# A change to a kernel

A Trainium2 kernel in raw Bass. Each change is traced through the code before it is run; then its result is given, and at the end why.

## The inputs

From the reference program:

~~~python
D_MODEL = 1024
BATCH = 1
SEQ = 1024
DEPTH = 2
DEC_BATCH = 8
DEC_SEQ = 16
PAST_LEN = 128
CHUNK = 64
N_HEADS = 16
HEAD_DIM = D_MODEL // N_HEADS
N_A_LAYERS = DEPTH // 2
N_B_LAYERS = DEPTH - N_A_LAYERS
BAND_CHUNKS = 8
BAND_PAST = BAND_CHUNKS * CHUNK
REL_CLIP = 128
N_REL = 2 * REL_CLIP + 1
D_FF = ((8 * D_MODEL // 3 + 255) // 256) * 256
Q_BLOCK = 128
EPS = 1e-6
NEG_INF = -1e30
kernel_name = "fox_yoco_chunkband_stream_step"
_drawn_inputs = setup_inputs
def setup_inputs(seed: int = 0) -> dict:
    key = jax.random.key(seed)
    ks = jax.random.split(key, 24)
    f32 = jnp.float32
    d_in = D_MODEL ** -0.5
    b_len = min(BAND_PAST, PAST_LEN)
    nrm = lambda k, shape, s: jax.random.normal(k, shape, f32) * s
    return {
        "x_prompt": nrm(ks[0], (BATCH, SEQ, D_MODEL), 1.0),
        "x_sample": nrm(ks[1], (DEC_BATCH, DEC_SEQ, D_MODEL), 1.0),
        "cache_a_k": nrm(ks[2], (N_A_LAYERS, DEC_BATCH, PAST_LEN, N_HEADS, HEAD_DIM), 1.0),
        "cache_a_v": nrm(ks[3], (N_A_LAYERS, DEC_BATCH, PAST_LEN, N_HEADS, HEAD_DIM), 1.0),
        "cache_a_logf": jax.nn.log_sigmoid(3.0 + nrm(ks[4], (N_A_LAYERS, DEC_BATCH, PAST_LEN, N_HEADS), 1.0)),
        "cache_b_k": nrm(ks[5], (DEC_BATCH, b_len, N_HEADS, HEAD_DIM), 1.0),
        "cache_b_v": nrm(ks[6], (DEC_BATCH, b_len, N_HEADS, HEAD_DIM), 1.0),
        "g_attn": 1.0 + nrm(ks[7], (DEPTH, D_MODEL), 0.02),
        "w_a_in": nrm(ks[8], (N_A_LAYERS, D_MODEL, 3 * D_MODEL + N_HEADS), d_in),
        "b_a_f": 3.0 + nrm(ks[9], (N_A_LAYERS, N_HEADS), 0.5),
        "w_a_out": nrm(ks[10], (N_A_LAYERS, D_MODEL, D_MODEL), d_in),
        "w_b_q": nrm(ks[11], (N_B_LAYERS, D_MODEL, D_MODEL), d_in),
        "rel_bias": nrm(ks[12], (N_B_LAYERS, N_HEADS, N_REL), 0.5),
        "w_b_out": nrm(ks[13], (N_B_LAYERS, D_MODEL, D_MODEL), d_in),
        "g_kv": 1.0 + nrm(ks[14], (D_MODEL,), 0.02),
        "w_kv": nrm(ks[15], (D_MODEL, 2 * D_MODEL), d_in),
        "g_ffn": 1.0 + nrm(ks[16], (DEPTH, D_MODEL), 0.02),
        "w_gate_up": nrm(ks[17], (DEPTH, D_MODEL, 2 * D_FF), d_in),
        "w_down": nrm(ks[18], (DEPTH, D_FF, D_MODEL), D_FF ** -0.5),
        "g_final": 1.0 + nrm(ks[19], (D_MODEL,), 0.02),
    }
def setup_inputs(seed=0):
    import zlib
    import numpy as np
    out = dict(_drawn_inputs(seed))
    spreads = {}
    factors = {'g_attn': 2.803, 'g_kv': 2.877, 'g_ffn': 2.837, 'g_final': 2.835}
    for name, (base, spread) in spreads.items():
        noise = np.random.default_rng([zlib.crc32(name.encode()), seed]).standard_normal(out[name].shape)
        drawn = base * np.exp(spread * noise) if base else spread * noise
        out[name] = __import__('jax').numpy.asarray(drawn.astype(out[name].dtype))
    for name, factor in factors.items():
        out[name] = (out[name] * factor).astype(out[name].dtype)
    return out
~~~

## The kernel

This version passes the check below. Parts that the changes do not touch are left out, as marked.

~~~python
from contextlib import ExitStack
import math
import concourse.bass as bass
from concourse import mybir
F32 = mybir.dt.float32
F32R = mybir.dt.float32r
ALU = mybir.AluOpType
ACT = mybir.ActivationFunctionType
P = 128
D = 1024
KC = D // P
HEADS = 16
HD = 64
PAIRS = HEADS // 2
QT = 8
NT = QT + 1
TOK = NT * P
STREAMS = 8
NEW = 16
CACHED = 128
KT = QT + STREAMS + 1
DFF = 2816
PIECES = 4
WC = 512
# ... lines 25 to 27 left out
SCALE = HD ** -0.5
# ... lines 29 to 33 left out
SPACE_AT = H_AT + 38656
# ... lines 35 to 37 left out
def wait(eng, sem, count):
    if isinstance(count, int) and count <= 0:
        return
    eng.wait_ge(sem, count)
class Phase:
    def __init__(self, nc, name):
        self.nc, self.name, self.ctx, self.sems = nc, name, ExitStack(), []
    def sem(self, what):
        self.sems.append(self.nc.alloc_semaphore(f"{self.name}_{what}"))
        return self.sems[-1]
    def sb(self, what, shape, dt=F32):
# ... lines 49 to 63 left out
            def _(sp):
                load_gains(sp)
            @block.gpsimd
            def _(pool):
                pool.memset(half[:], -0.5).then_inc(made, 1)
                pool.memset(ident[:], 0.0).then_inc(made, 1)
                pool.wait_ge(made, 2)
                pool.affine_select(out=ident[:], in_=ident[:], compare_op=ALU.not_equal, fill=1.0,
                                   base=0, pattern=[[-1, P]], channel_multiplier=1).then_inc(made, 1)
# ... lines 73 to 81 left out
class Norm:
    def __init__(self, ph, h, ident, half, xh, xl, ptr, x_in=None):
        self.ph, self.h, self.ident, self.half = ph, h, ident, half
        self.xh, self.xl, self.ptr, self.x_in = xh, xl, ptr, x_in
# ... lines 86 to 91 left out
        self.xn_ready, self.turned = ph.sem("xn_ready"), ph.sem("turned")
# ... lines 93 to 123 left out
    def views(self, half, t):
        cols = slice(t * P, (t + 1) * P)
        src = self.ptr[:, half, :].rearrange("p (c n) -> p c n", c=4)
        return self.xh[:, 4 * half:4 * half + 4, cols], self.xl[:, 4 * half:4 * half + 4, cols], src
    def high(self, act, t):
        for half in range(2):
            xh, _, src = self.views(half, t)
            act.wait_ge(self.turned, 2 * t + half + 1)
            act.activation(xh, src, ACT.Copy).then_inc(self.high_ready, 1)
    def low(self, dve, t):
        for half in range(2):
            xh, xl, src = self.views(half, t)
            dve.wait_ge(self.high_ready, 2 * t + half + 1)
            dve.tensor_tensor(xl, src, f32(xh), ALU.subtract).then_inc(self.low_ready, 1)
# ... lines 138 to 142 left out
    return act.activation(high, raw, ACT.Copy, scale=gain[:, c:c + 1])
# ... lines 144 to 147 left out
def product(pe, out, xh, xl, wh, wl, first, last, joined=False):
    pe.matmul(out, xh, wh, start=first, stop=False, skip_group_check=joined)
    pe.matmul(out, xh, wl, start=False, stop=False, skip_group_check=joined)
    return pe.matmul(out, xl, wh, start=False, stop=last, skip_group_check=joined)
class Chunk:
# ... lines 153 to 175 stand in the diff
            per = dmas_of(kind)
            body(Chunk(n, kind, before))
            before = {k: [b + per[k][x] for x, b in enumerate(v)] for k, v in before.items()}
    with Phase(nc, name) as ph:
        xh = ph.sb("xh", [P, KC, TOK], F32R)
        xl = ph.sb("xl", [P, KC, TOK], F32R)
        with Phase(nc, name + "w") as pw:
            wraw = pw.sb("raw", [P, KC, WC])
            wh = pw.sb("h", [P, KC, WC], F32R)
            wl = pw.sb("l", [P, KC, WC], F32R)
            th = pw.sb("th", [P, NTS, WC])
            tl = pw.sb("tl", [P, NTS, WC])
# ... lines 188 to 190 left out
            acc = pw.ps("acc", [P, 3, WC])
            ptr = pw.ps("ptr", [P, 2, WC])
            src = Norm(pw, h, ident, half, xh, xl, ptr, x_in)
            raw_loaded = pw.sem("raw_loaded")
# ... lines 195 to 201 stand in the diff
            t_done, th_done, tl_done = pw.sem("t_done"), pw.sem("th_done"), pw.sem("tl_done")
            t_stored = [pw.sem(f"t_stored{i}") for i in range(NTS)]
            ct = pw.ps("ct", [P, WC])
            c_loaded = [pw.sem(f"c_loaded{i}") for i in range(NCS)]
            c_done, ch_done, cl_done = pw.sem("c_done"), pw.sem("ch_done"), pw.sem("cl_done")
# ... lines 207 to 213 stand in the diff
                    if n:
# ... lines 215 to 221 stand in the diff
                    if between and c == 1:
                        between()
            def chunk_low(dve, n, between=None):
                for c in range(KC):
                    dve.wait_ge(wh_ready, KC * n + c + 1)
# ... lines 227 to 247 stand in the diff
                    here = sum(len(stage_stores(ck.kind, 0, u, None)) for u in range(t % NS, t, NS))
                wait(eng, stored[t % NS], 16 * (before + here))
# ... lines 250 to 260 stand in the diff
            def turned_high(act, ck, t):
                before = ck.before["turns"][0]
                wait(act, t_done, before + t + 1)
                wait_turned_slot(act, ck, t)
# ... lines 265 to 277 stand in the diff
            def turn_cached(pe, ck, t):
                before = ck.before["cturns"][0]
                craw_before = ck.before["craw"][t % NCS]
                pe.wait_ge(c_loaded[t % NCS], 16 * (craw_before + t // NCS + 1))
                wait(pe, cl_done, before + t)
# ... lines 283 to 285 left out
            def cached_high(act, ck, t):
                before = ck.before["cturns"][0]
                wait(act, c_done, before + t + 1)
                before = ck.before["cached"][t % NCS]
                here = sum(len(cached_stores(0, u, None, None)) for u in range(t % NCS, t, NCS))
                wait(act, c_stored[t % NCS], 16 * (before + here))
                act.activation(ch[:, t % NCS, :].bitcast(F32R), ct[:], ACT.Copy).then_inc(ch_done, 1)
            def cached_low(dve, ck, t):
                before = ck.before["cturns"][0]
                wait(dve, ch_done, before + t + 1)
# ... lines 296 to 315 stand in the diff
                    if load_x:
                        load_x(sp, 0, 2)
                    for i in range(PIECES):
                        part = slice(i * KC // PIECES, (i + 1) * KC // PIECES)
                        sp.dma_start(wraw[:, part, :], w_of(0)[:, part, :]).then_inc(piece_loaded[i], 16)
                    if load_x:
                        load_x(sp, 2, NT)
# ... lines 323 to 331 stand in the diff
                    def heads_stored():
                        for i in range(NTS):
                            sp.wait_ge(t_stored[i], 16 * totals["turned"][i])
                        for i in range(NCS):
# ... lines 336 to 342 stand in the diff
                        seen[kind] += 1
# ... lines 344 to 363 stand in the diff
                                cturns += 1
                                sp.wait_ge(cl_done, cturns)
                                for dst, s in cached_stores(i, u, ch[:, u % NCS, :], cl[:, u % NCS, :]):
                                    sp.dma_start(dst, s).then_inc(c_stored[u % NCS], 16)
                                if u + NCS < STREAMS:
                                    sp.dma_start(craw[:, u % NCS, :], cached(i, u + NCS)).then_inc(c_loaded[u % NCS], 16)
                            if kind in ("q", "k"):
                                pending = (kind, i, t)
# ... lines 372 to 380 stand in the diff
                            sp.wait_ge(stored[i], 16 * totals["stage"][i])
                @block.gpsimd
                def _(pool):
                    if gates:
                        gates.pool(pool)
                    for t in range(NT):
                        src.rsqrt(pool, t)
                @block.scalar
                def _(act):
                    src.squares(act, 0)
                    src.squares(act, 1)
# ... lines 392 to 398 stand in the diff
                                if t + 2 < NT:
# ... lines 400 to 415 stand in the diff
                    src.scaled(dve, 1)
# ... lines 417 to 423 stand in the diff
                                if t + 2 < NT:
# ... lines 425 to 431 stand in the diff
                                    after_tile(dve, ck, t - 1, turned_low, cached_low)
                                if t == NT - 1:
# ... lines 434 to 446 stand in the diff
                                if t + 1 < NT:
                                    src.turn(pe, t + 1)
                                src.ready(pe, t)
                            if gates:
                                gates.pe(pe, ck.n, t)
                            multiply(pe, ck.n, t)
                            if first:
                                if t:
                                    after_tile(pe, ck, t - 1, turn_tile, turn_cached)
                                if t == NT - 1:
                                    after_tile(pe, ck, t, turn_tile, turn_cached)
# ... lines 458 to 464 stand in the diff
        self.lf_p, self.lf_s, self.negcum, self.cq = lf_p, lf_s, negcum, cq
        self.wraw = ph.sb("g_wraw", [P, KC, HEADS])
# ... lines 467 to 478 left out
        self.turned, self.past_summed, self.summed = ph.sem("g_turned"), ph.sem("g_past_summed"), ph.sem("g_summed")
# ... lines 480 to 620 left out
    def __init__(self, nc, name, sem, ks_d, qh_d, ql_d, stores, negcum=None, toep=None):
        at = [self.AT]
        def take(what, shape, dt=F32):
# ... lines 624 to 626 left out
        self.sources, self.negcum, self.toep, self.stores = (ks_d, qh_d, ql_d), negcum, toep, 16 * stores
# ... lines 628 to 635 left out
        ks_d, qh_d, ql_d = self.sources
# ... lines 637 to 647 left out
        at = QT * P + x * P
# ... lines 649 to 651 left out
def attention_block(nc, name, ident, ks_d, qh_d, ql_d, v_parts, out_d, sums, next_w, first, cq=None, negcum=None,
# ... lines 653 to 656 left out
    N = HEADS * UH
    GH = 1 + QT // 2
    LT, LV, LO = 3, 5, 6
    TB, PB = 3, 4
    VP = 4
# ... lines 662 to 675 left out
    GROUPS_OF = []
# ... lines 677 to 688 left out
    STEPS = range(-1, N + LO)
# ... lines 690 to 704 left out
        here = range(KT * piece // VP, KT * (piece + 1) // VP)
        out = []
        for at, n, src in v_parts:
# ... lines 708 to 716 left out
        at = [SPACE_AT + 4 * KC * WC]
        def take(what, shape, dt=F32):
# ... lines 719 to 741 left out
        at[0] = first.end
# ... lines 743 to 761 left out
        t_done, th_done, tl_done = ph.sem("t_done"), ph.sem("th_done"), ph.sem("tl_done")
# ... lines 763 to 942 left out
            def _(act):
                def high(n):
                    hd, i = head_of(n), tile_of(n)
                    for j, cnt in parts_of(i):
                        r = round_of[n, j]
                        hi, _ = turned_views(n, j, cnt)
                        act.wait_ge(t_done, r + 1)
                        if pt_free(hd, i) > 0:
                            act.wait_ge(pv_done, pt_free(hd, i))
                        act.activation(hi, turned(n, r, cnt), ACT.Copy).then_inc(th_done, 1)
                def begun(hd):
                    r = begun_round[hd]
                    act.wait_ge(t_done, r + 1)
                    act.activation(half_st[:].rearrange("p (b x) -> p b x", b=STREAMS),
                                   tp[:, r % TB, 0:2 * P].rearrange("p (b u x) -> p b u x", b=STREAMS, u=2)[:, :, 0, :],
                                   ACT.Copy).then_inc(th_done, 1)
                def exp(n):
                    hd, i = head_of(n), tile_of(n)
                    s = n % PB
                    act.wait_ge(max_done, n + 1)
                    act.activation(ring(pr, n), ring(pr, n), ACT.Exp, bias=mneg[:, s:s + 1], scale=-1.0,
                                   accum_out=sums[:, i, hd:hd + 1]).then_inc(exp_done, 1)
                for s in STEPS:
                    n = turned_at(s)
                    if n is not None:
                        high(n)
                    if 0 <= s - 1 < N:
                        exp(s - 1)
                    if begun_at(s) is not None:
                        begun(begun_at(s))
# ... lines 973 to 980 left out
                def begun(hd):
                    r = begun_round[hd]
                    dve.wait_ge(th_done, r + 1)
                    dve.tensor_tensor(whole_st[:].rearrange("p (b x) -> p b x", b=STREAMS),
                                      tp[:, r % TB, 0:2 * P].rearrange("p (b u x) -> p b u x", b=STREAMS, u=2)[:, :, 1, :],
                                      half_st[:].rearrange("p (b x) -> p b x", b=STREAMS), ALU.add).then_inc(tl_done, 1)
# ... lines 987 to 1142 left out
class Final:
# ... lines 1144 to 1155 left out
    def rsqrt(self, pool, n):
        x, t = self.norm, self.order[n]
        pool.wait_ge(x.squared, NT + n + 1)
        pool.tensor_scalar(x.ms[:, t:t + 1], x.ss[:, t:t + 1], 1.0 / D, EPS,
                           ALU.mult, ALU.add).then_inc(x.mean_ready, 1)
# ... lines 1161 to 1163 left out
    def scaled(self, dve, n):
# ... lines 1165 to 1170 left out
        dve.scalar_tensor_tensor(self.norm.xn[:, n % 2, :], self.h[:, t, :], self.norm.rs[:, t:t + 1], self.g[:],
                                 ALU.mult, ALU.mult).then_inc(self.y_ready, 1)
# ... lines 1173 to 1178 left out
class Stats:
    def __init__(self, ph, half):
        self.half = half
# ... lines 1182 to 1188 stand in the diff
    K2 = KC // 2
    NB = 7
# ... lines 1191 to 1194 left out
    RAW = 3
    FC = FT // 2
    DOWN = (1, 2, 7, 6, 4, 5, 3)
    STEPS = len(DOWN) * FC
# ... lines 1199 to 1204 stand in the diff
    SUMS_AT = (6, 8, 10, 12)
    FIRST_SUM = 2
    EARLY, ROOM = 4, 6
    TILES = (0, 1, 2, 3, 4, 5, 8, 6, 7)
# ... lines 1209 to 1224 left out
    def tiles_in(s):
        return 5 if product_of(s) in WITH_STREAMS else 4
    tile_done, n = {}, 0
# ... lines 1228 to 1234 stand in the diff
        return tile_done[s, tiles_in(s) - 1]
    def group(groups, f):
        return [i for i, (a, b) in enumerate(groups) if a <= f < b][0]
    with Phase(nc, name) as ph:
# ... lines 1239 to 1241 left out
        at = [SPACE_AT]
        def take(what, shape, dt=F32, place=None):
# ... lines 1244 to 1246 left out
            if place is None:
                place = at[0]
# ... lines 1249 to 1256 left out
        at[0] = SPACE_AT
# ... lines 1258 to 1265 left out
        rows = take("rows", [P, 2, HEADS, HD])
# ... lines 1267 to 1269 left out
        at[0] = raw_at
# ... lines 1271 to 1313 left out
        kept = [ph.sem(f"kept{t}") for t in range(NT)]
# ... lines 1315 to 1322 left out
        xn_ready, turned = ph.sem("xn_ready"), ph.sem("turned")
        evac_done, diff_done, t_done = ph.sem("evac_done"), ph.sem("diff_done"), ph.sem("t_done")
        xh_ready, xl_ready = ph.sem("xh_ready"), ph.sem("xl_ready")
        sum_made, s_made, wh_ready, wl_ready = (ph.sem(s) for s in ("sum_made", "s_made", "wh_ready", "wl_ready"))
# ... lines 1327 to 1336 left out
        dwh_ready, dwl_ready = ph.sem("dwh_ready"), ph.sem("dwl_ready")
        s3_made, s2_made, s1_made, s4_made = (ph.sem(x) for x in ("s3_made", "s2_made", "s1_made", "s4_made"))
        dxh_ready, dxl_ready = ph.sem("dxh_ready"), ph.sem("dxl_ready")
# ... lines 1340 to 1398 left out
        with nc.Block() as block:
            @block.sync
            def _(sp):
# ... lines 1402 to 1492 left out
                for x in range(WS, STEPS):
# ... lines 1494 to 1499 left out
                    if end and x == step(3, 0):
                        sp.wait_ge(s4_made, 4)
                        sp.wait_ge(dxl_ready, step(5, 4))
                        end.load(sp)
                if end:
# ... lines 1505 to 1510 stand in the diff
                    n = turn_of[t]
                    pool.wait_ge(st.squared, n + 1)
                    pool.tensor_scalar(st.ms[:, t:t + 1], st.ss[:, t:t + 1], 1.0 / D, EPS, ALU.mult, ALU.add
# ... lines 1514 to 1517 left out
                def differences():
                    pool.wait_ge(evac_done, evacs[LAST_OF[0]])
                    pool.wait_ge(diff_done, diffs[LAST_OF[0]])
                    pool.tensor_tensor(out=x_in(0, 1), in0=x_in(0, 6), in1=x_in(0, 4), op=ALU.subtract).then_inc(t_done, 1)
                    pool.wait_ge(t_done, 1)
                    pool.tensor_tensor(out=x_in(0, 5), in0=x_in(0, 2), in1=x_in(0, 1), op=ALU.subtract).then_inc(t_done, 1)
                def first_sums(f):
                    pool.wait_ge(raw_in[f % 2], 32 * (f // 2 + 1))
                    if f >= 2:
                        pool.wait_ge(wl_ready, NB * (f - 1))
# ... lines 1528 to 1771 left out
            def _(dve):
# ... lines 1773 to 1916 left out
                def hidden_low(s):
                    dve.wait_ge(dxh_ready, s + 1)
                    for src, cols in hidden_of(s):
                        last = dve.tensor_tensor(xs[s % XS][:, 1, cols], src, f32(xs[s % XS][:, 0, cols]), ALU.subtract)
# ... lines 1921 to 2046 left out
            def _(pe):
# ... lines 2048 to 2069 left out
                def turn(t):
                    n = turn_of[t]
                    pe.wait_ge(xn_ready, n + 1)
                    if n:
                        before = TILES[n - 1]
                        pe.wait_ge(evac_done, evacs[before])
                        wait(pe, diff_done, diffs[before])
                    for half_ in range(2):
# ... lines 2078 to 2081 left out
                        last.then_inc(turned, 1)
                def multiply(f, p, y):
# ... lines 2084 to 2086 left out
                    if y == 0:
                        pe.wait_ge(wl_ready, k + 1)
# ... lines 2089 to 2096 left out
                    high, low = ring(k, 0), ring(k, 1)
                    bh, bl = x_part(y, p, 0), x_part(y, p, 1)
                    out = out_of(f, p, y)
                    for c in range(K2):
# ... lines 2101 to 2112 stand in the diff
                        first, last = (c == 0 and (p in (1, 7, 4) or (p == 5 and j == 4))), c == FC - 1
                        ins = product(pe, down_bank(s, j), x[:, 0, part], x[:, 1, part], w[:, 0, :], w[:, 1, :],
                                      first, last, joined=True)
                        if (s, j) in tile_done:
                            ins.then_inc(down_done, 1)
# ... lines 2118 to 2143 left out
                    if x < NT - EARLY:
                        turn(TILES[EARLY + x])
# ... lines 2146 to 2153 stand in the diff
        return ap.rearrange(pattern)
    x_p = a["x_prompt"][0]
    x_s = flat(a["x_sample"], "b t d -> (b t) d")
    y_p, y_s = y_p[0], flat(y_s, "b t d -> (b t) d")
# ... lines 2158 to 2165 left out
        return nc.dram_tensor(name, shape, F32, kind="Internal").ap()
    qh_d, ql_d = scratch("q_high", (HEADS, P, TOK)), scratch("q_low", (HEADS, P, TOK))
# ... lines 2168 to 2172 left out
    h_d, hid_d = scratch("residual", (P, NT, D)), scratch("hidden", (DFF // P, P, 2, TOK // 2))
    line = scratch("distances", (HEADS, TOEP))
    toep = scratch("band_bias", (HEADS, P, TOEP - P)), scratch("stream_bias", (HEADS, P, CACHED + NEW))
# ... lines 2176 to 2187 stand in the diff
        out = []
        for dst, row, t, src in to:
            for hh in range(2):
                heads = dst[i * 8:(i + 1) * 8].rearrange("(j x) r n -> x r j n", x=2)[hh]
                out.append((heads[row:row + HD, :, t * P:(t + 1) * P],
                            None if src is None else
                            src[hh * HD:(hh + 1) * HD, :].rearrange("r (j n) -> r j n", n=P)))
        return out
    def cached_stores(i, b, high, low):
# ... lines 2197 to 2204 stand in the diff
        return [(dst[:, i * WC:(i + 1) * WC], s)]
    def band_stage(kind, i, t, s):
        full, kept_p, kept_s = (None, bkp, bks) if kind == "k" else (vb_d, bvp, bvs)
        cols = slice(i * WC, (i + 1) * WC)
# ... lines 2209 to 2218 left out
    with Phase(nc, "all") as al:
# ... lines 2220 to 2224 left out
        x_in = [al.sem(f"x_in{t}") for t in range(NT)]
        kept = al.sem("kept")
        def load_x(sp, t0, t1):
            for t in range(t0, t1):
                sp.dma_start(h[:, t, :], x_p[t * P:(t + 1) * P, :] if t < QT else x_s).then_inc(x_in[t], 16)
        def keep_rows(sp):
            for dst, src in ((bks, cbk), (bvs, cbv)):
                sp.dma_start(dst[:, 0:CACHED - NEW, :], src[:, NEW:, :]).then_inc(kept, 16)
# ... lines 2233 to 2241 left out
        w_in = a["w_a_in"][0]
        w_qkv = weights(w_in)
# ... lines 2244 to 2250 stand in the diff
                                                   (w_in[:, 3 * D:], a["b_a_f"][0], a["cache_a_logf"][0]),
                                                   lfp, lfs, negcum, cq), ahead=fox_first)
        w_out = a["w_a_out"][0]
        with Phase(nc, "first_out") as first:
            wraw = first.sb("w", [P, KC, WC]), nc.alloc_sbuf_tensor_at("first_w1", [P, KC, WC], F32, offset=SPACE_AT + 4 * KC * WC)
# ... lines 2256 to 2258 left out
        out_ffn_block(nc, "ffn0", h, h_d, hid_d, wt_d, ident, half, at_d, sums, (wraw, w_here),
                      a["g_ffn"][0], a["w_gate_up"][0], a["w_down"][0], keep=keep_rows,
                      distances=Distances(a["rel_bias"][0], line, toep, al.sem))
        w_kv, w_q = weights(a["w_kv"]), weights(a["w_b_q"][0])
# ... lines 2263 to 2269 stand in the diff
            wraw = second.sb("w", [P, KC, WC]), nc.alloc_sbuf_tensor_at("second_w1", [P, KC, WC], F32, offset=SPACE_AT + 4 * KC * WC)
            w_here = [al.sem(f"second_w{i}") for i in range(2)]
            attention_block(nc, "band", ident, ks_d, qh_d, ql_d, parts(vb_d[0:QT * P], cbv, vb_d[QT * P:]), at_d, sums,
# ... lines 2273 to 2283 stand in the diff
INPUTS = ["x_prompt", "x_sample", "cache_a_k", "cache_a_v", "cache_a_logf", "cache_b_k", "cache_b_v", "g_attn",
          "w_a_in", "b_a_f", "w_a_out", "w_b_q", "rel_bias", "w_b_out", "g_kv", "w_kv", "g_ffn", "w_gate_up",
          "w_down", "g_final"]
# ... lines 2287 to 2300 left out
~~~

## The check

Each version is built for the chip and then run in the instruction-level simulator with its race detector on. The run must end, and the outputs must be finite and agree with the reference within bounds. A version can fail by a data race, a semaphore race, a deadlock, NaN or inf, wrong values, a read of memory that it has not written, or a refusal by the build. The simulator fills memory that was never written with NaN and refuses most reads of bytes that still belong to an earlier tile.

## Change 1, to the kernel above

~~~diff
--- before.py
+++ after.py
@@ -153,23 +153,36 @@
     def __init__(self, n, kind, before):
         self.n, self.kind, self.before = n, kind, before
 def dense_block(nc, name, h, ident, half, w_of, kinds, gain_of=lambda n: None,
-                stage_stores=None, turned_stores=None, cached=None, cached_stores=None, x_in=None, load_x=None,
+                stage_stores=None, query_stores=None, turned_stores=None, cached=None, cached_stores=None, x_in=None, load_x=None,
                 gains_loaded=None, gate=None, ahead=None):
     chunks = len(kinds)
     NS, NTS, NCS = 3, 3, 2
+    SPANS = 3
+    SPAN = TOK // SPANS
+    NQ = SPANS * WC // P
+    def tiles_of(kind):
+        return NQ if kind == "q" else NT
+    def begun(n):
+        return sum(tiles_of(x) for x in kinds[:n])
+    def emptied(queries, n, t):
+        full = sum(tiles_of(x) for x in kinds[:n] if (x == "q") == queries)
+        return full + (t + 1 if (kinds[n] == "q") == queries else 0)
     def dmas_of(kind):
         stage = [0] * NS
         turned = [0] * NTS
         cach = [0] * NCS
-        for t in range(NT):
-            if kind in ("v", "k"):
+        for t in range(tiles_of(kind)):
+            if kind == "q":
+                turned[t % NTS] += len(query_stores(0, 0, slice(0, SPAN), None, None))
+            else:
                 stage[t % NS] += len(stage_stores(kind, 0, t, None))
-            if kind in ("q", "k"):
-                turned[t % NTS] += len(turned_stores(kind, 0, t, None, None))
-            if kind == "k" and t < STREAMS:
-                cach[t % NCS] += len(cached_stores(0, t, None, None))
+            if kind == "k":
+                turned[t % NTS] += len(turned_stores(0, t, None, None))
+                if t < STREAMS:
+                    cach[t % NCS] += len(cached_stores(0, t, None, None))
         return {"stage": stage, "turned": turned, "cached": cach, "craw": [STREAMS // 2] * 2 if kind == "k" else [0, 0],
-                "turns": [NT if kind in ("q", "k") else 0], "cturns": [STREAMS if kind == "k" else 0]}
+                "turns": [NT if kind == "k" else 0], "halves": [tiles_of(kind) if kind in ("q", "k") else 0],
+                "cturns": [STREAMS if kind == "k" else 0]}
     def chunks_of(eng, body):
         before = {k: [0] * len(v) for k, v in dmas_of("").items()}
         for n, kind in enumerate(kinds):
@@ -195,7 +208,7 @@
             gates = gate(pw, src, ptr) if gate else None
             piece_loaded = [pw.sem(f"piece_loaded{i}") for i in range(PIECES)]
             wh_ready, wl_ready, w_used = pw.sem("wh_ready"), pw.sem("wl_ready"), pw.sem("w_used")
-            acc_ready, acc_used = pw.sem("acc_ready"), pw.sem("acc_used")
+            acc_ready, acc_used, q_used = pw.sem("acc_ready"), pw.sem("acc_used"), pw.sem("q_used")
             stage = pw.sb("stage", [P, NS, WC])
             stored = [pw.sem(f"stored{i}") for i in range(NS)]
             kt = pw.ps("kt", [P, WC])
@@ -207,7 +220,7 @@
             c_stored = [pw.sem(f"c_stored{i}") for i in range(NCS)]
             def chunk_high(act, n, between=None):
                 if n:
-                    act.wait_ge(raw_loaded, 16 * n)
+                    act.wait_ge(raw_loaded, 16 * PIECES * n)
                 elif gains_loaded:
                     act.wait_ge(*gains_loaded)
                 for c in range(KC):
@@ -215,7 +228,7 @@
                         if c < KC - 1:
                             act.wait_ge(w_used, (KC - 1) * (n - 1) + c + 1)
                         else:
-                            act.wait_ge(acc_ready, NT * n)
+                            act.wait_ge(acc_ready, begun(n))
                     elif c % (KC // PIECES) == 0:
                         act.wait_ge(piece_loaded[c // (KC // PIECES)], 16)
                     split_high(act, wh[:, c, :], wraw[:, c, :], gain_of(n), c).then_inc(wh_ready, 1)
@@ -227,21 +240,45 @@
                     split_low(dve, wl[:, c, :], wraw[:, c, :], wh[:, c, :], gain_of(n), c).then_inc(wl_ready, 1)
                     if between and c == 1:
                         between()
+            def acc_free(pe, n, t):
+                t -= 3
+                while t < 0:
+                    n -= 1
+                    if n < 0:
+                        return
+                    t += tiles_of(kinds[n])
+                if kinds[n] == "q":
+                    pe.wait_ge(q_used, emptied(True, n, t))
+                else:
+                    pe.wait_ge(acc_used, emptied(False, n, t))
             def multiply(pe, n, t):
-                if t >= 3 or n:
-                    pe.wait_ge(acc_used, NT * n + t - 2)
-                rows = slice(t * P, (t + 1) * P)
+                acc_free(pe, n, t)
                 for c in range(KC):
                     if t == 0:
                         pe.wait_ge(wl_ready, KC * n + c + 1)
-                    last = product(pe, acc[:, t % 3, :], xh[:, c, rows], xl[:, c, rows],
-                                   wh[:, c, :], wl[:, c, :], c == 0, c == KC - 1)
-                    if t == NT - 1 and c < KC - 1:
+                    if kinds[n] == "q":
+                        feats, rows = slice(t // SPANS * P, (t // SPANS + 1) * P), slice(t % SPANS * SPAN, (t % SPANS + 1) * SPAN)
+                        last = product(pe, acc[:, t % 3, 0:SPAN], wh[:, c, feats], wl[:, c, feats],
+                                       xh[:, c, rows], xl[:, c, rows], c == 0, c == KC - 1)
+                    else:
+                        rows = slice(t * P, (t + 1) * P)
+                        last = product(pe, acc[:, t % 3, :], xh[:, c, rows], xl[:, c, rows],
+                                       wh[:, c, :], wl[:, c, :], c == 0, c == KC - 1)
+                    if t == tiles_of(kinds[n]) - 1 and c < KC - 1:
                         last.then_inc(w_used, 1)
                 last.then_inc(acc_ready, 1)
+            def query_high(act, ck, t):
+                act.wait_ge(acc_ready, begun(ck.n) + t + 1)
+                wait_turned_slot(act, ck, t)
+                act.activation(th[:, t % NTS, 0:SPAN].bitcast(F32R), acc[:, t % 3, 0:SPAN], ACT.Copy, scale=SCALE
+                               ).then_inc(th_done, 1)
+            def query_low(dve, ck, t):
+                dve.wait_ge(th_done, ck.before["halves"][0] + t + 1)
+                dve.scalar_tensor_tensor(tl[:, t % NTS, 0:SPAN].bitcast(F32R), acc[:, t % 3, 0:SPAN], SCALE,
+                                         th[:, t % NTS, 0:SPAN], ALU.mult, ALU.subtract).then_inc(q_used, 1)
             def empty(eng, ck, t):
                 n = ck.n
-                eng.wait_ge(acc_ready, NT * n + t + 1)
+                eng.wait_ge(acc_ready, begun(n) + t + 1)
                 before = ck.before["stage"][t % NS]
                 here = 0
                 if ck.kind in ("v", "k"):
@@ -250,11 +287,11 @@
                 before = ck.before["turns"][0]
                 wait(eng, t_done, before + (t - NS + 1 if ck.kind != "v" else 0))
                 eng.activation(stage[:, t % NS, :], acc[:, t % 3, :], ACT.Copy,
-                               scale=SCALE if ck.kind == "q" else 1.0).then_inc(acc_used, 1)
+                               ).then_inc(acc_used, 1)
             def turn_tile(pe, ck, t):
-                before = ck.before["turns"][0]
-                pe.wait_ge(acc_used, NT * ck.n + t + 1)
-                wait(pe, tl_done, before + t)
+                n, u = (ck.n, t) if t >= 0 else (ck.n - 1, NT - 1)
+                pe.wait_ge(acc_used, emptied(False, n, u))
+                wait(pe, tl_done, ck.before["turns"][0] + t)
                 for j in range(4):
                     last = pe.transpose(kt[:, j * P:(j + 1) * P], stage[:, t % NS, j * P:(j + 1) * P], ident[:])
                 last.then_inc(t_done, 1)
@@ -265,13 +302,15 @@
                 act.activation(th[:, t % NTS, :].bitcast(F32R), kt[:], ACT.Copy).then_inc(th_done, 1)
             def wait_turned_slot(eng, ck, t):
                 before = ck.before["turned"][t % NTS]
-                if t >= 0:
-                    here = sum(len(turned_stores(ck.kind, 0, u, None, None)) for u in range(t % NTS, t, NTS))
+                if t < 0:
+                    here = -len(turned_stores(0, NT - 1, None, None))
+                elif ck.kind == "q":
+                    here = sum(len(query_stores(0, 0, slice(0, SPAN), None, None)) for u in range(t % NTS, t, NTS))
                 else:
-                    here = -len(turned_stores(kinds[ck.n - 1], 0, NT - 1, None, None))
+                    here = sum(len(turned_stores(0, u, None, None)) for u in range(t % NTS, t, NTS))
                 wait(eng, t_stored[t % NTS], 16 * (before + here))
             def turned_low(dve, ck, t):
-                before = ck.before["turns"][0]
+                before = ck.before["halves"][0]
                 wait(dve, th_done, before + t + 1)
                 dve.tensor_tensor(tl[:, t % NTS, :].bitcast(F32R), kt[:], th[:, t % NTS, :],
                                   ALU.subtract).then_inc(tl_done, 1)
@@ -296,20 +335,14 @@
                 dve.tensor_tensor(cl[:, t % NCS, :].bitcast(F32R), ct[:], ch[:, t % NCS, :],
                                   ALU.subtract).then_inc(cl_done, 1)
             def turned_before(ck):
-                return ck.n > 0 and kinds[ck.n - 1] in ("q", "k")
+                return ck.n > 0 and kinds[ck.n - 1] == "k"
             def after_tile(eng, ck, t, turned_part, cached_part):
                 if t == 0:
                     if turned_before(ck):
                         turned_part(eng, ck, -1)
-                elif ck.kind in ("q", "k"):
+                elif ck.kind == "k":
                     turned_part(eng, ck, t - 1)
-                    if ck.kind == "k":
-                        cached_part(eng, ck, t - 1)
-            def leftover(eng, turned_part):
-                if kinds[-1] in ("q", "k"):
-                    before = {k: [sum(dmas_of(x)[k][i] for x in kinds) for i in range(len(v))]
-                              for k, v in dmas_of("").items()}
-                    turned_part(eng, Chunk(chunks, "v", before), -1)
+                    cached_part(eng, ck, t - 1)
             with nc.Block() as block:
                 @block.sync
                 def _(sp):
@@ -323,9 +356,16 @@
                     if gates:
                         gates.load(nc, sp)
                     seen = {}
-                    def store_turned(kind, i, t, turns):
-                        sp.wait_ge(tl_done, turns)
-                        for dst, s in turned_stores(kind, i, t, th[:, t % NTS, :], tl[:, t % NTS, :]):
+                    def store_turned(kind, i, t, count):
+                        if kind == "q":
+                            sp.wait_ge(q_used, count)
+                            at = t % SPANS * SPAN
+                            stores = query_stores(i, t // SPANS, slice(at, at + SPAN), th[:, t % NTS, 0:SPAN],
+                                                  tl[:, t % NTS, 0:SPAN])
+                        else:
+                            sp.wait_ge(tl_done, count)
+                            stores = turned_stores(i, t, th[:, t % NTS, :], tl[:, t % NTS, :])
+                        for dst, s in stores:
                             sp.dma_start(dst, s).then_inc(t_stored[t % NTS], 16)
                     totals = {k: [sum(dmas_of(x)[k][i] for x in kinds) for i in range(len(v))]
                               for k, v in dmas_of("").items()}
@@ -336,7 +376,8 @@
                             sp.wait_ge(c_stored[i], 16 * totals["cached"][i])
                         if gates:
                             gates.all_stored(sp)
-                    turns = cturns = 0
+                    turns = {"q": 0, "k": 0}
+                    cturns = 0
                     pending = None
                     for n, kind in enumerate(kinds):
                         i = seen.setdefault(kind, 0)
@@ -344,20 +385,22 @@
                         if kind == "k":
                             for t in range(NCS):
                                 sp.dma_start(craw[:, t, :], cached(i, t)).then_inc(c_loaded[t], 16)
-                        if n + 1 < chunks:
-                            sp.wait_ge(wl_ready, KC * (n + 1))
-                            sp.dma_start(wraw[:], w_of(n + 1)).then_inc(raw_loaded, 16)
-                        for t in range(NT):
+                        for t in range(tiles_of(kind)):
+                            if n + 1 < chunks and 1 <= t <= PIECES:
+                                if t == 1:
+                                    sp.wait_ge(wl_ready, KC * (n + 1))
+                                part = slice((t - 1) * KC // PIECES, t * KC // PIECES)
+                                sp.dma_start(wraw[:, part, :], w_of(n + 1)[:, part, :]).then_inc(raw_loaded, 16)
                             if gates:
                                 gates.sync(sp, n, t)
                             if kind in ("v", "k"):
-                                sp.wait_ge(acc_used, NT * n + t + 1)
+                                sp.wait_ge(acc_used, emptied(False, n, t))
                                 where = ahead.last_stored if (n, t) == (chunks - 1, NT - 1) else stored[t % NS]
                                 for dst, s in stage_stores(kind, i, t, stage[:, t % NS, :]):
                                     sp.dma_start(dst, s).then_inc(where, 16)
                             if pending:
-                                turns += 1
-                                store_turned(*pending, turns)
+                                turns[pending[0]] += 1
+                                store_turned(*pending, turns[pending[0]])
                                 pending = None
                             if kind == "k" and t:
                                 u = t - 1
@@ -372,9 +415,6 @@
                             if (n, t) == (chunks - 1, 4):
                                 heads_stored()
                                 ahead.load(sp)
-                    if pending:
-                        turns += 1
-                        store_turned(*pending, turns)
                     totals["stage"][(NT - 1) % NS] -= len(stage_stores(kinds[-1], 0, NT - 1, None))
                     for i in range(NS):
                         if totals["stage"][i]:
@@ -392,7 +432,7 @@
                     chunk_high(act, 0, lambda: src.high(act, 0))
                     def chunk(ck):
                         first = ck.n == 0
-                        for t in range(NT):
+                        for t in range(tiles_of(ck.kind)):
                             if first:
                                 if t:
                                     src.high(act, t)
@@ -400,16 +440,19 @@
                                     src.squares(act, t + 2)
                             if gates:
                                 gates.act(act, ck.n, t)
-                            if t == NT - 1 and ck.n < chunks - 1:
+                            if t == tiles_of(ck.kind) - 1 and ck.n < chunks - 1:
                                 chunk_high(act, ck.n + 1)
-                            if not (first and t == 0):
+                            if ck.kind == "q":
+                                if t == 0:
+                                    after_tile(act, ck, t, turned_high, cached_high)
+                                query_high(act, ck, t)
+                            elif not (first and t == 0):
                                 empty(act, ck, t - 1 if first else t)
                                 if first and t == NT - 1:
                                     after_tile(act, ck, t - 1, turned_high, cached_high)
                                     empty(act, ck, t)
                                 after_tile(act, ck, t - 1 if first and t < NT - 1 else t, turned_high, cached_high)
                     chunks_of(act, chunk)
-                    leftover(act, turned_high)
                 @block.vector
                 def _(dve):
                     src.scaled(dve, 0)
@@ -417,7 +460,7 @@
                     chunk_low(dve, 0, lambda: src.low(dve, 0))
                     def chunk(ck):
                         first = ck.n == 0
-                        for t in range(NT):
+                        for t in range(tiles_of(ck.kind)):
                             if first:
                                 if t:
                                     src.low(dve, t)
@@ -425,7 +468,7 @@
                                     src.scaled(dve, t + 2)
                             if gates:
                                 gates.dve(dve, ck.n, t)
-                            if t == NT - 1 and ck.n < chunks - 1:
+                            if t == tiles_of(ck.kind) - 1 and ck.n < chunks - 1:
                                 chunk_low(dve, ck.n + 1)
                             if first:
                                 if t:
@@ -434,13 +477,14 @@
                                     after_tile(dve, ck, t, turned_low, cached_low)
                             else:
                                 after_tile(dve, ck, t, turned_low, cached_low)
+                            if ck.kind == "q":
+                                query_low(dve, ck, t)
                     chunks_of(dve, chunk)
-                    leftover(dve, turned_low)
                 @block.tensor
                 def _(pe):
                     def chunk(ck):
                         first = ck.n == 0
-                        for t in range(NT):
+                        for t in range(tiles_of(ck.kind)):
                             if first:
                                 if t == 0:
                                     src.turn(pe, 0)
@@ -458,7 +502,6 @@
                             else:
                                 after_tile(pe, ck, t, turn_tile, turn_cached)
                     chunks_of(pe, chunk)
-                    leftover(pe, turn_tile)
 class Gate:
     def __init__(self, ph, norm, ptr, ident, gain, sources, lf_p, lf_s, negcum, cq):
         self.xh, self.xl, self.ptr, self.ident, self.gain, self.sources = norm.xh, norm.xl, ptr, ident, gain, sources
@@ -1182,7 +1225,7 @@
         self.ss, self.ms, self.rs = ph.sb("ss", [P, NT]), ph.sb("ms", [P, NT]), ph.sb("rs", [P, NT])
         self.squared, self.mean_ready, self.rs_ready = ph.sem("squared"), ph.sem("mean_ready"), ph.sem("rs_ready")
 def out_ffn_block(nc, name, h, h_d, hid_d, wt_d, ident, half, att_d, sums, first_w, g_ap, wgu, wdn, final=None,
-                  keep=None, distances=None):
+                  keep=None, distances=None, stored_before=None):
     FT = DFF // P
     HALF = TOK // 2
     WIDE = (2 * P, HALF - 2 * P)
@@ -1199,6 +1242,7 @@
     WITH_STREAMS = (1, 2, 5, 3)
     UPPER, LOWER = (0, 1, 4, 5), (2, 3, 6, 7)
     WS, XS = 8, 4
+    BY_TILE = XS
     G1, G2 = (6, 7, 0, 2), (1, 3, 5, 4)
     XG = ((0, 1), (1, 3), (3, 5), (5, 7), (7, 8), (8, 10), (10, 12), (12, 14), (14, 16), (16, 18), (18, 20), (20, 22))
     SUMS = (7, 5, 6, 4)
@@ -1228,7 +1272,7 @@
     for s in range(STEPS):
         last_of_product = s % FC == FC - 1
         for j in range(tiles_in(s)):
-            if last_of_product or j == tiles_in(s) - 1:
+            if last_of_product or (j == tiles_in(s) - 1 and s < STEPS - BY_TILE):
                 n += 1
                 tile_done[s, j] = n
     def step_done(s):
@@ -1505,6 +1549,8 @@
                     for t in range(NT):
                         end.store(sp, t)
                     end.all_stored(sp)
+                if stored_before:
+                    sp.wait_ge(*stored_before)
             @block.gpsimd
             def _(pool):
                 def rsqrt(t):
@@ -2101,12 +2147,13 @@
                         last = product(pe, out, high[:, c, :], low[:, c, :], bh[:, c, :], bl[:, c, :],
                                        c == 0, c == K2 - 1)
                     last.then_inc(prod, 1)
-                def down(s):
+                def down(s, tiles):
                     p, c = product_of(s), s % FC
-                    pe.wait_ge(dwl_ready, s + 1)
-                    pe.wait_ge(dxl_ready, s + 1)
+                    if 0 in tiles:
+                        pe.wait_ge(dwl_ready, s + 1)
+                        pe.wait_ge(dxl_ready, s + 1)
                     x, w = xs[s % XS], ws[s % WS]
-                    for j in range(tiles_in(s)):
+                    for j in tiles:
                         if c == 0:
                             bank_free(p, j)
                         part = slice(j * P, (j + 1) * P)
@@ -2146,8 +2193,11 @@
                 for f in range(1, FT):
                     for p, y in events_of(f):
                         multiply(f, p, y)
-                for x in range(STEPS):
-                    down(x)
+                for x in range(STEPS - BY_TILE):
+                    down(x, range(tiles_in(x)))
+                for j in range(tiles_in(STEPS - 1)):
+                    for x in range(STEPS - BY_TILE, STEPS):
+                        down(x, (j,))
 def build(nc, a, o):
     (y_p, y_s, ak_p, av_p, lf_p, bk_p, bv_p, ak_s, av_s, lf_s, bk_s, bv_s) = o
     def flat(ap, pattern):
@@ -2176,12 +2226,14 @@
     def weights(w, at=0):
         v = w.rearrange("(c p) n -> p c n", p=P)
         return lambda n: v[:, :, bass.ds(n * WC + at, WC)]
-    def turned_stores(kind, i, t, high, low):
-        if kind == "q":
-            to = [(qh_d, u * HD, t, high) for u in range(2)] + [(ql_d, u * HD, t, low) for u in range(2)]
-        else:
-            to = split_to(high, low, t)
-        return place(i, to)
+    def query_stores(i, j, cols, high, low):
+        out = []
+        for dst, part in ((qh_d, high), (ql_d, low)):
+            for hh in range(2):
+                to = dst[i * 8 + 2 * j + hh].rearrange("(u r) n -> r u n", u=2)[:, :, cols]
+                src = None if part is None else part[hh * HD:(hh + 1) * HD].rearrange("r (o n) -> r o n", o=1)
+                out.append((to, src if src is None else src.to_broadcast([HD, 2, src.shape[2]])))
+        return out
     def split_to(high, low, t):
         return [(ks_d, 0, t, high), (ks_d, HD, t, low)]
     def place(i, to):
@@ -2197,8 +2249,8 @@
         return place(i, split_to(high, low, QT + b))
     def new_key_tile(kind, t):
         return KT - 1 if kind == "k" and t == QT else t
-    def fox_turned(kind, i, t, high, low):
-        return turned_stores(kind, i, new_key_tile(kind, t), high, low)
+    def key_stores(i, t, high, low):
+        return place(i, split_to(high, low, new_key_tile("k", t)))
     def fox_stage(kind, i, t, s):
         prompt, sample = (akp, aks) if kind == "k" else (avp, avs)
         dst = prompt[t * P:(t + 1) * P] if t < QT else sample
@@ -2244,7 +2296,7 @@
         fox_first = FirstHead(nc, "fox", al.sem, ks_d, qh_d, ql_d, len(fox_stage("v", 1, NT - 1, None)), negcum=negcum)
         dense_block(nc, "qkv", h, ident, half, lambda n: w_qkv((4, 0, 1, 2, 3, 5)[n]), "vqqkkv",
                     gain_of=lambda n: gain["attn0"], gains_loaded=(gains_in, 16 * len(names)),
-                    stage_stores=fox_stage, turned_stores=fox_turned,
+                    stage_stores=fox_stage, query_stores=query_stores, turned_stores=key_stores,
                     cached=lambda i, b: cak[b, :, i * WC:(i + 1) * WC], cached_stores=cached_stores,
                     x_in=x_in, load_x=load_x,
                     gate=lambda ph, norm, ptr: Gate(ph, norm, ptr, ident, gain["attn0"],
@@ -2263,7 +2315,7 @@
         band_first = FirstHead(nc, "band", al.sem, ks_d, qh_d, ql_d, len(band_stage("v", 1, NT - 1, None)), toep=toep)
         dense_block(nc, "band_in", h, ident, half, lambda n: w_q(n - 3) if n in (3, 4) else w_kv((2, 0, 1, 0, 0, 3)[n]),
                     "vkkqqv", gain_of=lambda n: gain["attn1" if n in (3, 4) else "kv"],
-                    stage_stores=band_stage, turned_stores=fox_turned,
+                    stage_stores=band_stage, query_stores=query_stores, turned_stores=key_stores,
                     cached=lambda i, b: cbk[b, :, i * WC:(i + 1) * WC], cached_stores=cached_stores, ahead=band_first)
         w_out = a["w_b_out"][0]
         with Phase(nc, "second_out") as second:
@@ -2273,11 +2325,8 @@
                             [(wraw[i], weights(w_out)(i), w_here[i]) for i in range(2)], band_first, toep=toep)
         out_ffn_block(nc, "ffn1", h, h_d, hid_d, wt_d, ident, half, at_d, sums, (wraw, w_here),
                       a["g_ffn"][1], a["w_gate_up"][1], a["w_down"][1],
-                      final=(a["g_final"], lambda t: y_p[t * P:(t + 1) * P, :] if t < QT else y_s))
-        with nc.Block() as block:
-            @block.sync
-            def _(sp):
-                sp.wait_ge(kept, 32)
+                      final=(a["g_final"], lambda t: y_p[t * P:(t + 1) * P, :] if t < QT else y_s),
+                      stored_before=(kept, 32))
 OUTPUTS = [(1, 1024, 1024), (8, 16, 1024), (1, 1, 1024, 16, 64), (1, 1, 1024, 16, 64), (1, 1, 1024, 16),
            (1, 512, 16, 64), (1, 512, 16, 64), (1, 8, 16, 16, 64), (1, 8, 16, 16, 64), (1, 8, 16, 16),
            (8, 128, 16, 64), (8, 128, 16, 64)]
~~~

### Trace

1. Hunks in order.
- `dense_block` signature and counters: `query_stores`, `SPANS`, `SPAN`, `NQ`, `tiles_of`, `begun`, `emptied`; `dmas_of` gains "halves" and drops "q" from "turns".
- Semaphore `q_used` is new; `raw_loaded` now counts 16 * PIECES per chunk; the last weight piece waits `begun(n)`.
- `multiply` gets `acc_free` and a swapped operand order for "q"; `query_high` and `query_low` write th/tl slots straight from acc.
- `empty`, `turn_tile`, `wait_turned_slot`, `turned_low`, `turned_before` and `after_tile` are re-counted; `leftover` is removed.
- Sync: the weight load is cut into four at t = 1..4; `store_turned` has two counters; the trailing pending store is removed.
- The engine loops run `tiles_of(ck.kind)` trips.
- `out_ffn_block`: `stored_before`, `BY_TILE`, `tile_done`, and `down(s, tiles)` tile by tile for the last four steps.
- `build`: `query_stores`, `key_stores`, and the final block folded into ffn1.

2. Shapes. SPAN = 1152 / 3 = 384 and NQ = 3 * 512 / 128 = 12. For "q" the matmul is `wh[:, c, feats]` (128 columns, stationary) against `xh[:, c, rows]` (384 columns, moving), out `acc[:, t % 3, 0:SPAN]`, which is 1536 bytes of a 2 KiB bank. The Trainium skill's PSUM page asks for one matmul output within one bank, and this is. `product` then forms wh·xh, wh·xl and wl·xh, the same three terms as before. Both kind strings start with "v", so by the first "q" chunk all of xh/xl has been consumed once by chunk 0.

3. Do the acc slots stay aligned when chunks differ in length? Both 9 and 12 are multiples of 3, so the tile three earlier always has the same slot. In "vqqkkv", chunk 1 t=0 gives t=-3, then n=0, t=6: `acc_used` ≥ 7. Chunk 1 t=3 gives `q_used` ≥ 1. Chunk 2 t=0 gives chunk 1 tile 9: `q_used` ≥ 10. Chunk 3 t=0: `q_used` ≥ 12+10 = 22. Chunk 3 t=3: `acc_used` ≥ 9+1 = 10. Each equals the count that the emptying engine reaches at that tile. `query_low` waits on `th_done`, so `q_used` also covers the ScalarE read. The three engines then hold three different banks; no collision.

4. Do `th_done` counts match "halves"? qkv: queries give 1..12 and 13..24; chunk 3's k tile 0 waits 24+0+1 = 25, its tile 7 makes 32, and its tile 8 is done in chunk 4 at t=0, waiting 33-1+1 = 33. Band "vkkqqv": chunk 3 has halves 18; ScalarE runs `turned_high(-1)` first (the 18th), then `query_high(0)` (the 19th). VectorE runs `after_tile` first, waiting 18, then `query_low`, waiting 18+0+1 = 19. The orders agree.

5. Slot reuse of th/tl. Each "q" tile has 4 stores, four tiles per slot, 16 per slot and chunk, as `dmas_of` counts. Band chunk 3, `turned_high(-1)`: slot -1 % 3 = 2, the total less tile 8's stores, so tile 5's stores are awaited. `query_high(2)` then waits for the full total, tile 8 included; SyncE issues that store at chunk 3 t=0 from `pending`, after `tl_done` ≥ 18. Chunk 4 t=2 needs chunk 3's tile 11, stored at chunk 4 t=0 after `q_used` ≥ 12. The waits always name the whole sum issued on that slot, so the DMA page's warning about partial counts on a shared semaphore does not apply.

6. `dmas_of("")` now enters the else branch and calls `stage_stores("", 0, t, None)`. `fox_stage` takes its else pair; `band_stage` likewise selects the v side in its printed line. The callers use only `len(v)`, so the counts are harmless.

7. Weight loads. At t = 1 SyncE waits `wl_ready` ≥ 8(n+1), so wraw has been read, and pieces (0:2), (2:4), (4:6), (6:8) go out at t = 1..4. `chunk_high(n+1)` waits 64(n+1), the full total issued. Can it stall? ScalarE reaches that wait at the last tile (8 or 11); SyncE needs only tile 4's `acc_used` or tile 3's `q_used` before piece four, both issued earlier. PE's tile 11 needs `q_used` for tile 8, issued earlier on ScalarE and VectorE. `w_used` still gives 7 per chunk, on tile 11 for "q". No cycle.

8. Key path. `turn_tile(-1)` in band chunk 3 waits `acc_used` ≥ emptied(False, 2, 8) = 27, reached in chunk 2, and `tl_done` ≥ 17. `empty` for chunk 5 waits `t_done` ≥ 18, and PE issues the 18th in chunk 3 (band) or after `multiply(5, 0)` (qkv), which needs only tile 6 of chunk 4. Chunk 4 k, t=0: 9-2 = 7, meaning tile 6 of stage slot 0 was turned. Both block lists end in "v", so the removed `leftover` and trailing pending had nothing to do; pending is drained at chunk 5 t=0, before `heads_stored` at t=4.

9. Query stores. Features t // 3 * 128 of chunk i hold heads i*8 + 2j + hh, rows hh*64. The target is `"(u r) n -> r u n"`, both 64-row copies, columns t % 3 * 384. The old `place` with rows u * HD wrote the same cells. The source repeats through a zero step in a middle dimension, while its partitions come from dim 0; the DMA page permits a repeating source. Destination elements are named once.

10. `query_low`: PSUM acc times the immediate SCALE minus SBUF th, one PSUM input, output to SBUF. Legal, and high plus low equals acc / 8 as before.

11. Down steps. STEPS = 77, so the tail is 73..76, all in the product p=3 (steps 66..76), c = 7..10, five tiles. Does a missing key hurt? `step_done` for 73..75 would raise; a ring of XS = 4 asks at most 76-4 = 72, and WS = 8 asks 68. The callers are left out, but any distance of 4 or more is served. Counts: `n` advances through step 72, then j = 0..4 of step 76; PE increments in that same order, since 73..75 carry no key.

12. Could the tail deadlock? j = 0 waits `dxl_ready` up to 77 before any other tail tile is run. Step 76's hidden slot is 0, freed by step 72, already signalled; slots 73..76 are four distinct xs and four of eight ws. Tiles 1..4 follow the waits in PE order. The `bank_free` branch (c == 0) is not met, nor is a `first`.

13. `stored_before=(kept, 32)`: two DMAs of 16 each in ffn0, waited in full by SyncE in ffn1. `kept` in `build` is the outer semaphore, not the ffn's local list. The wait that the removed block held is retained.

14. Unseen: the `Gate` bodies, which now get t = 9..11 in "q" chunks. The printed lines show no fault there and nothing can be concluded from them.

15. Weighing: every count traced agrees. The riskiest new access is the acc slot shared between `acc_used` and `q_used` owners, closed by `pe.wait_ge(q_used, emptied(True, n, t))`; next is the tail ring, closed by `BY_TILE = XS`. The residual risk is the gate with its longer trips. The forecast is a pass.

Verdict before the run: it passes the check (chance of passing: 83 in 100).

### Result

The version passed the check. It also gave the right result on a Trainium2 chip.

## Why change 1 passed

A near version deadlocked:

~~~text
DeadlockException: Deadlock detected!
simulate(): machine quiescent with 53 timeline(s) still parked — deadlock:
  core 0 I-20465: parked on SemWait { wait: SyncWait { sync_type: semaphore, id: 146, ant_name: Some("band_inw_tl_done"), wait_mode: sem_ge_imm, wait_value: Some(18), wait_reg: None }, receive_overhead_ns: 0 }
  core 0 I-20983: parked on SemWait { wait: SyncWait { sync_type: semaphore, id: 149, ant_name: Some("band_inw_t_stored2"), wait_mode: sem_ge_imm, wait_value: Some(384), wait_reg: None }, receive_overhead_ns: 8 }
[cut]
~~~

From that version to this one:

~~~diff
--- before.py
+++ after.py
@@ -303,10 +303,10 @@
             def wait_turned_slot(eng, ck, t):
                 before = ck.before["turned"][t % NTS]
-                if ck.kind == "q":
+                if t < 0:
+                    here = -len(turned_stores(0, NT - 1, None, None))
+                elif ck.kind == "q":
                     here = sum(len(query_stores(0, 0, slice(0, SPAN), None, None)) for u in range(t % NTS, t, NTS))
-                elif t >= 0:
+                else:
                     here = sum(len(turned_stores(0, u, None, None)) for u in range(t % NTS, t, NTS))
-                else:
-                    here = -len(turned_stores(0, NT - 1, None, None))
                 wait(eng, t_stored[t % NTS], 16 * (before + here))
             def turned_low(dve, ck, t):
@@ -444,7 +444,7 @@
                                 chunk_high(act, ck.n + 1)
                             if ck.kind == "q":
-                                query_high(act, ck, t)
                                 if t == 0:
                                     after_tile(act, ck, t, turned_high, cached_high)
+                                query_high(act, ck, t)
                             elif not (first and t == 0):
                                 empty(act, ck, t - 1 if first else t)
@@ -471,6 +471,4 @@
                             if t == tiles_of(ck.kind) - 1 and ck.n < chunks - 1:
                                 chunk_low(dve, ck.n + 1)
-                            if ck.kind == "q":
-                                query_low(dve, ck, t)
                             if first:
                                 if t:
@@ -480,4 +478,6 @@
                             else:
                                 after_tile(dve, ck, t, turned_low, cached_low)
+                            if ck.kind == "q":
+                                query_low(dve, ck, t)
                     chunks_of(dve, chunk)
                 @block.tensor
~~~

The fragile place is band chunk 3, kind "q", which must finish chunk 2's key tile 8 through `turned_high(-1)`. Each key tile makes 4 stores, and slot 2 carries tiles 2, 5 and 8: 12 stores per chunk, 24 over chunks 1 and 2. Tile 8's own stores cannot be issued before `turned_high(-1)` and `turned_low(-1)` have run, because SyncE first waits `tl_done` ≥ 18.

The passing version tests `if t < 0:` first and subtracts tile 8's 4 stores, so it waits 16 * (24 - 4) = 320, which tile 5's stores complete.

The near version tested `if ck.kind == "q":` first. With t = -1 its sum runs over `range(2, -1, 3)`, which is empty, so it waits 16 * 24 = 384. The message shows exactly `band_inw_t_stored2` at 384 and `band_inw_tl_done` at 18. ScalarE's `turned_high` and SyncE's `store_turned` are the likely owners, since the message names no engine; PE's `turn_tile(-1)` asks only 17. The rule comes from the code: a wait must not count a store that is issued after the waiting work. In "vqqkkv" no "q" follows "k", so only the band block is exposed.

The trace in hindsight. Step 5 decided it: it ran slot 2 at t = -1 and found "the total less tile 8's stores", which is 320. Step 15 ranked other accesses as riskier, yet the cause was covered.

Step 7 is false in "SyncE needs only tile 4's acc_used or tile 3's q_used": the fourth piece is issued before those waits, so tile 3's `acc_used` or tile 2's `q_used` is the last, and key chunks also wait `tl_done` and `cl_done`. Step 8's "needs only tile 6 of chunk 4" omits `wl_ready` at t = 0. Neither changes the finding.

Steps 11 and 12 rested on left-out ring waits, step 14 on left-out `Gate` bodies; the pass settles that these runs end correctly.

To carry over. When a chunk of a new kind can follow one with a deferred tile, evaluate the slot wait at t = -1 with numbers, and check that it leaves out the stores that the deferred tile itself must first enable.
